# A change to a kernel

A Trainium2 kernel in raw Bass. Each change is traced through the code before it is run; then its result is given, and at the end why.

## The inputs

From the reference program:

~~~python
D_MODEL = 2048
BATCH = 1
SEQ = 256
DEPTH = 1
CHUNK = 64
N_META = 16
HEAD_DIM = 128
SB_HEADS = 8
FOX_HEADS = 8
SB_WIDTH = SB_HEADS * HEAD_DIM
FOX_WIDTH = FOX_HEADS * HEAD_DIM
MIX_WIDTH = SB_WIDTH + FOX_WIDTH
C_IN = 3 * SB_WIDTH + 4 * FOX_WIDTH + FOX_HEADS
Q_BLOCK = 128
PEER_HEADS = 8
PEER_TOPK = 16
N_KEYS = 128
N_EXPERTS = N_KEYS * N_KEYS
D_KEY = 256
PEER_BLOCK = 128
EPS = 1e-6
N_ATTN_HEADS = 8
ATTN_WIDTH = N_ATTN_HEADS * HEAD_DIM
MOBA_BLOCK = 256
MOBA_TOPK = 3
Q_CHUNK = 32
ROPE_THETA = 10000.0
SSM_WIDTH = D_MODEL // 2
SSM_GROUP = 16
SSM_GROUPS = SSM_WIDTH // SSM_GROUP
SSM_STATE = 64
FFN_HIDDEN = 5632
CONV_WIDTH = 3
N_BRANCHES = 2
N_MOD = 6
IN_WIDTH = 3 * ATTN_WIDTH + SSM_WIDTH + N_BRANCHES * D_MODEL
NEG_INF = -1e30
_drawn_inputs = setup_inputs
def setup_inputs(seed=0):
    out = dict(first_inputs(seed))
    for name, value in second_inputs(seed + 1).items():
        if name != "x":
            out[name + "_2"] = value
    return out
def setup_inputs(seed=0):
    import zlib
    import numpy as np
    out = dict(_drawn_inputs(seed))
    spreads = {}
    factors = {'fox_q_gain': 4.75,
     'fox_k_gain': 5.353,
     'sb_out_gain': 2.991,
     'fox_out_gain': 4.491,
     'norm_ffn': 2.714,
     'b_mod_2': 7.94,
     'norm1_g_2': 8.0,
     'q_norm_g_2': 8.0,
     'k_norm_g_2': 8.0,
     'ssm_lambda_re_2': 64.0,
     'ssm_lambda_im_2': 64.0,
     'ssm_log_dt_2': 64.0,
     'ssm_b_re_2': 64.0,
     'ssm_b_im_2': 64.0,
     'ssm_c_re_2': 64.0,
     'ssm_c_im_2': 64.0,
     'w_glu_2': 3.336,
     'b_glu_2': 196.793,
     'norm2_g_2': 8.0,
     'conv_b_2': 33.473}
    for name, (base, spread) in spreads.items():
        noise = np.random.default_rng([zlib.crc32(name.encode()), seed]).standard_normal(out[name].shape)
        drawn = base * np.exp(spread * noise) if base else spread * noise
        out[name] = __import__('jax').numpy.asarray(drawn.astype(out[name].dtype))
    for name, factor in factors.items():
        out[name] = (out[name] * factor).astype(out[name].dtype)
    return out
~~~

## The kernel

This version passes the check below. Parts that the changes do not touch are left out, as marked.

~~~python
from contextlib import ExitStack, contextmanager
import numpy as np
import concourse.bass as bass
from concourse import mybir
F32 = mybir.dt.float32
F32R = mybir.dt.float32r
I32 = mybir.dt.int32
U32 = mybir.dt.uint32
ALU = mybir.AluOpType
ACT = mybir.ActivationFunctionType
AX = mybir.AxisListType
P = 128
# ... lines 13 to 26 left out
N_SUB = 128
# ... lines 28 to 44 left out
STREAM = [("w_in", 112), ("w_out", 32), ("w_query", 32), ("peer_u", 256), ("peer_v", 256), ("w_in_2", 128),
          ("w_glu", 8), ("w_attn_br", 16), ("w_ssm_br", 16), ("w_out_2", 32), ("w_up", 176), ("w_down", 88)]
FIRST = {}
_n = 0
for _name, _halves in STREAM:
    FIRST[_name] = _n
# ... lines 51 to 53 left out
class Steps:
    def __init__(self, eng, sem):
        self.eng, self.sem, self.done, self.turn = eng, sem, 0, 0
    def link(self, ins):
        ins.then_inc(self.sem, 1)
        self.done += 1
        self.eng.wait_ge(self.sem, self.turn + self.done)
    @contextmanager
    def loop(self, turns, links, first=0):
        with self.eng.Fori(first, turns) as i:
            self.done -= first * links
            before, self.turn = self.done, i * links
            yield i
            assert self.done - before == links, (self.done - before, links)
            self.turn = 0
            self.done = before + links * turns
def quarter(q):
    return slice(q * HALF // 2, (q + 1) * HALF // 2)
def build(nc, d, out):
    ctx = ExitStack()
    with ctx:
# ... lines 75 to 149 left out
        ga = region(0, N_SUB, SEQ)
        TAIL = 88
        qx = region(TAIL * SEQ, 16, SEQ)
        sx = region((TAIL + 16) * SEQ, 2, 16, N_SUB)
# ... lines 154 to 204 left out
        x1_saved, x1_back, x0_again = sem("x1_saved"), sem("x1_back"), sem("x0_again")
# ... lines 206 to 234 left out
        sb_z, sb_soft, sb_vt, sb_v, sb_log, sb_after, sb_logw, sb_expw, sb_out, sb_free, sb_squared, sb_added, sb_summed = (
            sem("sb_" + n) for n in "z soft vt v log after logw expw out free squared added summed".split())
# ... lines 237 to 239 left out
        ma_staged, ma_scores, ma_v, ma_max, ma_exp, ma_p, ma_pt, ma_ptc, ma_out = (
            sem("ma_" + n) for n in "staged scores v max exp p pt ptc out".split())
# ... lines 242 to 246 left out
        row_ready, best_ready, best_exp, picks_done, picks_turned, picks_ready = (
            sem("pk_" + n) for n in "row best exp done turned ready".split())
        cols_hot, rows_hot, gates_done, gates_used, gelu_used = (
            sem("g_" + n) for n in "cols rows done used gelu".split())
# ... lines 251 to 253 left out
        ang_ready, sin_ready, rot_sq, swapped, rot_done = (sem("r_" + n) for n in "ang sin sq swapped done".split())
# ... lines 255 to 271 left out
        def _(sp):
# ... lines 273 to 276 left out
            for name, halves in STREAM:
                with sp.Fori(0, halves // RING) as g:
# ... lines 279 to 286 left out
        def _(pool):
# ... lines 288 to 307 left out
            with pool.Fori(0, MOD_EARLY) as part:
# ... lines 309 to 337 left out
            with pool.Fori(MOD_FIRST, N_MOD) as part:
# ... lines 339 to 342 left out
            pool.wait_ge(stage_lo, N_SUB)
# ... lines 344 to 350 left out
        def _(pe):
# ... lines 352 to 355 left out
            def dense(name, chunk0, width, turns=None, inputs=None):
                first, n = turns or (0, dict(STREAM)[name] // 8)
                if inputs is not None:
                    dense_turn(name, chunk0, width, first, inputs=inputs)
                    first += 1
                with pe.Fori(first, n) as g:
# ... lines 362 to 381 left out
            def dense_turn(name, chunk0, width, g, after=None, inputs=None, halves=None, shift=0):
                h0_ = FIRST[name]
                o = KEYS - width
                if True:
                    for c in range(4):
                        pe.wait_ge(banks_free, g * 4 + (chunk0 + c + 1))
                        for half in range(2):
                            for kc in range(8):
                                if kc % 4 == 0:
                                    pe.wait_ge(lo_ready, g * 16 + 2 * (RING + h0_ + 2 * c + half) + kc // 4 + 1)
                                    if inputs is not None and c == 0:
                                        pe.wait_ge(in_ready, inputs + 2 * half + kc // 4 + 1)
                                at_ = slice(kc * P, (kc + 1) * P)
                                hi, lo = (hhi[:, half * 8:, o:], hlo[:, half * 8:, o:]) if halves is None else halves[half]
                                last = three(PS[:, (c + shift) % 4, 0:width], whi[:, half, at_], wlo[:, half, at_], hi[:, kc, :], lo[:, kc, :],
                                             half == 0 and kc == 0, half == 1 and kc == 7)
                                if kc % 4 == 3:
                                    last.then_inc(quarters_used, 1)
                        if after is not None:
                            after(c)
            def dense_step(name, chunk0, c, inputs=None, width=SEQ):
# ... lines 403 to 405 left out
                for half in range(2):
                    for kc in range(8):
                        if kc % 4 == 0:
                            pe.wait_ge(lo_ready, 2 * (RING + h0_ + 2 * c + half) + kc // 4 + 1)
                            if inputs is not None:
                                pe.wait_ge(in_ready, inputs + 2 * half + kc // 4 + 1)
                        at_ = slice(kc * P, (kc + 1) * P)
                        last = three(PS[:, c % 2, 0:width], whi[:, half, at_], wlo[:, half, at_],
                                     hhi[:, half * 8 + kc, o:], hlo[:, half * 8 + kc, o:],
                                     half == 0 and kc == 0, half == 1 and kc == 7)
                        if kc % 4 == 3:
                            last.then_inc(quarters_used, 1)
            def dense_half(name, chunk0, base, hi=hhi[:, :, META:], lo=hlo[:, :, META:]):
                h0_ = FIRST[name]
                with pe.Fori(0, dict(STREAM)[name] // 8) as g:
                    for c in range(8):
                        pe.wait_ge(banks_free, g * 8 + (chunk0 + c + 1))
                        for kc in range(8):
                            if kc % 4 == 0:
                                pe.wait_ge(lo_ready, g * 16 + 2 * (RING + h0_ + c) + kc // 4 + 1)
                            at_ = slice(kc * P, (kc + 1) * P)
                            last = three(PS[:, (c + 2) % 4, 0:SEQ], whi[:, c % 2, at_], wlo[:, c % 2, at_],
                                         hi[:, base + kc, :], lo[:, base + kc, :], kc == 0, kc == 7)
                            if kc % 4 == 3:
                                last.then_inc(quarters_used, 1)
            def spread(name, turns, first, staged):
                h0_ = FIRST[name]
                def body(g, opening):
                    for b in range(4):
                        pe.wait_ge(stage_lo, g * 4 + (staged + b + 1))
                        for half in range(2):
                            if opening and b == 0 and half == 1:
                                pe.wait_ge(banks_free, 4 + 336 + 2 * FC)
                            for m in range(8):
                                if m % 4 == 0:
                                    pe.wait_ge(lo_ready, g * 16 + 2 * (RING + h0_ + 2 * b + half) + m // 4 + 1)
                                mm = half * 8 + m
                                at_ = slice(m * P, (m + 1) * P)
                                last = three(PS[:, (mm // 2 + 4) % 8, (mm % 2) * SEQ:(mm % 2 + 1) * SEQ], whi[:, half, at_],
                                             wlo[:, half, at_], hhi[:, b % 2, META:], hlo[:, b % 2, META:],
                                             opening and b == 0 and mm % 2 == 0, False, skip_group_check=True)
                                if m % 4 == 3:
                                    last.then_inc(quarters_used, 1)
                if first:
# ... lines 450 to 458 stand in the diff
                        for half in range(2):
                            for q in range(2):
                                pe.wait_ge(lo_ready, g * 16 + 2 * (RING + h0_ + 2 * b + half) + q + 1)
                                for t in range(2):
                                    o_ = slice(META + t * P, META + (t + 1) * P)
                                    bank = PS[:, t * 4 + half * 2 + q, :]
                                    pe.matmul(bank, hhi[:, b % 2, o_], whi[:, half, quarter(q)], start=opens, stop=False, skip_group_check=True)
                                    pe.matmul(bank, hhi[:, b % 2, o_], wlo[:, half, quarter(q)], start=False, stop=False, skip_group_check=True)
# ... lines 467 to 475 stand in the diff
                                     start=True, stop=True)
                last.then_inc(mod_summed, 1)
            pe.wait_ge(consts_ready, 2)
            for g in range(4):
                pe.wait_ge(squares, g + 1)
                for q in range(4):
                    last = pe.matmul(PS[32 * q:32 * q + 32, 7, 0:KEYS], ones[:, 0:32], sq0[:, 4 * g + q, :], start=g == 0, stop=g == 3)
            last.then_inc(sums_by_four, 1)
            pe.wait_ge(sums_kept, 1)
            pe.matmul(PS[:, 6, 0:KEYS], ones[:, :], rstd[:, 1, :], start=True, stop=True).then_inc(sums, 1)
            def fox_scores(h):
                pe.wait_ge(qk_ready, 2 * h + 2)
                pe.wait_ge(fa_ptc, 2 * h)
                for t in range(2):
                    n = META + P if t == 0 else KEYS
                    z = PS[:, 2, 0:n] if t == 0 else PS[:, 2, META + P:META + P + n]
                    pe.matmul(z, fox_q[:, h, META + t * P:META + (t + 1) * P], fox_k[:, h, 0:n], start=True, stop=False)
                    last = pe.matmul(z, ident[0:HEADS, h:h + 1].to_broadcast([HEADS, P]), negf[:, 0:n], start=False, stop=True)
                last.then_inc(fa_scores, 1)
            def fox_values_turned(h):
                pe.wait_ge(banks_free, 4 + 16 + h + 1)
                for k in range(2):
                    pe.transpose(PS[:, 3, k * P:(k + 1) * P], fox_v[:, h, META + k * P:META + (k + 1) * P], ident[:, :])
                pe.transpose(PS[0:META, 3, 2 * P:3 * P], fox_v[:, h, 0:META], ident[:, :]).then_inc(fa_vt, 1)
            def fox_weights_turned(h):
                pe.wait_ge(fa_p, h + 1)
                pe.wait_ge(fa_v, 2 * h + 2)
                second = META + P
                for k, at_ in enumerate((META, second + META, second + META + P)):
                    pe.transpose(PS[:, 2, k * P:(k + 1) * P], fox_P[:, at_:at_ + P], ident[:, :])
                for t, at_ in enumerate((0, second)):
                    last = pe.transpose(PS[0:META, 3, t * P:(t + 1) * P], fox_P[:, at_:at_ + META], ident[:, :])
                last.then_inc(fa_pt, 1)
# ... lines 509 to 599 left out
            for n in range(KC):
                pe.wait_ge(banks_free, 56 + n + 1)
                for half in range(2):
                    hi, lo = (fox_hi, fox_lo) if half == 0 else (hhi[:, 0:8, META:], hlo[:, 0:8, META:])
                    for kc in range(8):
                        if kc % 4 == 0:
                            pe.wait_ge(lo_ready, 2 * (RING + FIRST["w_out"] + 2 * n + half) + kc // 4 + 1)
                            if n == 0:
                                pe.wait_ge(in_ready, SPLITS["h"] + 2 * half + kc // 4 + 1)
                        at_ = slice(kc * P, (kc + 1) * P)
                        last = three(PS[:, (n + 2) % 4, 0:SEQ], whi[:, half, at_], wlo[:, half, at_], hi[:, kc, :], lo[:, kc, :],
                                     half == 0 and kc == 0, half == 1 and kc == 7)
# ... lines 612 to 614 left out
            sum_squares(sq0[:, :, META:], squares_mid, added_mid)
            dense("w_query", 72, SEQ, inputs=SPLITS["merged"])
            pe.wait_ge(banks_free, 4 + 88)
            pe.wait_ge(keys_in, 16)
            for n in range(8):
                t, q4 = n // 4, n % 4
                for k in range(4):
                    hp = q4 * 4 + k
                    last = pe.matmul(PS[:, n, k * P:(k + 1) * P], qx[:, hp, t * P:(t + 1) * P],
                                     keysx[:, hp * P:(hp + 1) * P], start=True, stop=True)
                last.then_inc(sx_done, 1)
            pe.wait_ge(sx_copied, 8)
            pe.wait_ge(modw_used, MOD_FIRST * KC + MOD_RING)
            dense_turn("peer_u", 88, SEQ, 0, lambda k: sum_mod(modmid, 4 * k, 4 * k + 4, 0, 7))
            dense("peer_u", 88, SEQ, (1, GATED // 4))
            pe.wait_ge(picks_done, 48)
            for n in range(6):
                pe.transpose(PS[:, 4 + n // 4, (n % 4) * P:(n % 4 + 1) * P], sel[:, n % 3, n // 3, :],
                             ident[:, :]).then_inc(picks_turned, 1)
            def gate_sums(bank, rows, cols):
                for k in range(4):
                    last = pe.matmul(PS[:, bank, k * P:(k + 1) * P], rows[:, k, :], cols[:, k, :], start=True, stop=True)
                last.then_inc(gates_done, 1)
            with pe.Fori(GATED // 4, N_SUB // 4) as g:
                def gates_beside(k):
                    pe.wait_ge(rows_hot, g * 4 + (k + 1 - GATED))
                    pe.wait_ge(cols_hot, g * 4 + (k + 1 - GATED))
                    pe.wait_ge(gates_used, g * 4 + (k + 1 - GATED))
                    gate_sums(4 + k, rows_one, cols_one)
                dense_turn("peer_u", 88, SEQ, g, gates_beside)
            for k in range(4):
                pe.wait_ge(rows_hot, BESIDE + min(k + 1, 2))
                pe.wait_ge(cols_hot, BESIDE + k + 1)
# ... lines 648 to 655 stand in the diff
                    for t in range(2):
# ... lines 657 to 662 stand in the diff
            last.then_inc(sums, 1)
            pe.wait_ge(modw_used, N_MOD * KC + MOD_RING)
            for n in range(5):
                sum_mod(modlate.rearrange("p a b -> p (a b)"), 8 * n, 8 * n + 8, 0, 7)
            def project(n):
                pe.wait_ge(bc_in[n % 2], 16 * (n // 2) + 16)
                pe.wait_ge(banks_free, 4 + 216 + n + 1)
                pe.wait_ge(bc_used, n)
                for q in range(4):
                    for part in range(2):
                        last = pe.matmul(PS[:, 2 + q, part * SEQ:(part + 1) * SEQ], bst[32 * q:32 * q + 32, n % 2, part, :],
                                         p2[32 * q:32 * q + 32, 24 + n, :], start=True, stop=True)
                last.then_inc(s5_bu, 1)
            def read_out(n):
                p, q_, ta, tb = s5_set[n % 2]
                pe.wait_ge(s5_x, n + 1)
                pe.wait_ge(s5_ys, n)
                for k, (part, of) in enumerate(((0, ta), (2, tb), (1, q_), (1, p))):
                    for q in range(4):
                        last = pe.matmul(PS[32 * q:32 * q + 32, 6, 0:SEQ], cc[:, part, 4 * n + q, :], of[:, q, :],
                                         start=k == 0, stop=k == 3)
                last.then_inc(s5_y, 1)
            def spread_two(r):
                if r == 0:
                    pe.wait_ge(head_rstd, 2)
                else:
                    pe.wait_ge(qk_ready, 16 + r)
                for k in range(2):
                    n = QK_ROUNDS[r] + k
                    last = pe.matmul(PS[:, 7, k * SEQ:(k + 1) * SEQ], spread_of(n),
                                     rstd[:, 0, 0:SEQ], start=True, stop=True)
                last.then_inc(head_wide, 1)
            def swap_two(r):
# ... lines 696 to 756 left out
            for c in range(64):
                dense_step("w_in_2", 216, c, SPLITS["h2"] if c == 0 else None)
# ... lines 759 to 768 left out
            def early_chunk(g, c):
                pe.wait_ge(banks_free, 336 + 4 * g + c + (3 if g == 0 and c < 2 else 1))
                for kc in range(KC):
                    half = kc // 8
                    if kc % 4 == 0:
                        pe.wait_ge(lo_ready, 2 * (RING + FIRST["w_up"] + 8 * g + 2 * c + half) + kc // 4 % 2 + 1)
# ... lines 775 to 777 left out
                    last = three(PS[:, c, 0:SEQ + 2], whi[:, half, at_], wlo[:, half, at_], early[:, 0, kc, 0:SEQ + 2],
# ... lines 779 to 788 left out
            spread("w_down", FC // 4, True, N_SUB)
        @block.scalar
        def _(sc):
# ... lines 792 to 800 left out
            def copy_out(name, chunk0, tiles, at, dst, func, width):
                with sc.Fori(0, tiles // 4) as g:
# ... lines 803 to 806 left out
            def copy_squares(name, dst, squares_to, width, turns=(0, 4)):
                with sc.Fori(*turns) as g:
# ... lines 809 to 816 left out
            def split_only(name, tiles):
                with sc.Fori(0, tiles // 4) as g:
                    for k in range(4):
                        split(g, FIRST[name], 2 * k + 2)
            def split_input(n, src, base, group, o, shift=None):
                for k in range(src.shape[1] // group):
                    sc.wait_ge(in_f32, n + k + 1)
                    if shift is not None:
# ... lines 825 to 830 left out
            def spread_in(name, turns, of, staged, last, lead=0, of_lead=None, beside=None):
                def body(g, end, of, to=None):
                    for k in range(4):
                        if not (end and k == 3):
                            sc.wait_ge(quarters_used, g * 16 + 2 * (PAIRS + FIRST[name] + 2 * k))
                            f(hhi[:, (k + 1) % 2, META:], to if to is not None and k == 3 else of(g * 4 + (k + 1)),
                              ACT.Copy).then_inc(stage_hi, 1)
                        if not (end and last and k == 3):
                            split(g, FIRST[name], 2 * k + 2)
                if lead:
                    f(hhi[:, 0, META:], of_lead(0), ACT.Copy).then_inc(stage_hi, 1)
                    with sc.Fori(0, lead - 1) as g:
                        body(g, False, of_lead)
                    body(lead - 1, False, of_lead, of(4 * lead))
                    sc.wait_ge(stage_lo, 4 * lead)
                    sc.dma_start(x2[:, :, :], d["x1"]).then_inc(x1_back, 16)
                if beside is not None:
                    for g in range(lead, 9):
                        body(g, False, of)
                        beside(g)
                    lead = 9
                with sc.Fori(lead, turns - 1) as g:
                    body(g, False, of)
                body(turns - 1, True, of)
# ... lines 855 to 868 left out
            def split_quarter(m, q):
                if q == 0:
                    sc.wait_ge(raw_in[m % RING], 16 * (m // RING + 1))
                sc.wait_ge(quarters_used, 2 * m + q + 1)
                f(whi[:, m % PAIRS, quarter(q)], raw[:, m % RING, quarter(q)], ACT.Copy).then_inc(hi_ready, 1)
            def split_half(m):
                for q in range(2):
                    split_quarter(m, q)
# ... lines 877 to 964 left out
            with sc.Fori(0, 4) as g:
# ... lines 966 to 980 left out
            def gelus(g, start, k):
                split(g, FIRST["peer_u"] + 2 * start, 2 * k + 2)
                sc.wait_ge(quarters_used, g * 16 + 2 * (PAIRS + FIRST["peer_u"] + 2 * (start + k + 1)))
                f(ga[:, g * 4 + (start + k), :], PS[:, k, 0:SEQ], ACT.Gelu).then_inc(banks_free, 1)
            def gelu_out(start, turns):
                with sc.Fori(0, turns) as g:
# ... lines 987 to 1000 left out
            with sc.Fori(0, 15) as u:
# ... lines 1002 to 1005 left out
            for c in range(GATED, N_SUB):
                b = c - GATED
                if b > 0:
                    sc.wait_ge(gates_done, b)
                for k in range(4):
                    i = f(rows_one[:, k, :], ramp[:, 0:P], ACT.Abs, scale=-1.0, bias=picked[:, 0, 4 * b + k:4 * b + k + 1])
                s.link(i)
                f(rows_one, rows_one, ACT.Relu, scale=-1.0, bias=1.0).then_inc(rows_hot, 1)
                split(0, FIRST["peer_u"], 2 * c + 2)
                sc.wait_ge(quarters_used, 2 * (PAIRS + FIRST["peer_u"] + 2 * (c + 1)))
                if b > 0:
                    if b > 1:
                        sc.wait_ge(gelu_used, b - 1)
                    f(scrap[:, 0:4 * b], PS[:, c % 4, 0:4 * b], ACT.Gelu)
                f(ga[:, c, 4 * b:], PS[:, c % 4, 4 * b:SEQ], ACT.Gelu).then_inc(banks_free, 1)
            sc.wait_ge(quarters_used, 2 * (PAIRS + FIRST["peer_v"]))
            for k in range(2):
                for t in range(4):
                    token = 4 * (BESIDE + k) + t
                    i = f(rows_end[:, k, t, :], ramp[:, 0:P], ACT.Abs, scale=-1.0, bias=picked[:, 0, token:token + 1])
                s.link(i)
                f(rows_end[:, k, :, :], rows_end[:, k, :, :], ACT.Relu, scale=-1.0, bias=1.0).then_inc(rows_hot, 1)
            sc.wait_ge(gates_used, 4 + SEQ // 4)
            def state_steps(g):
                if g == 4:
                    sc.wait_ge(x1_saved, 16)
                    sc.dma_start(convw, d["convw"]).then_inc(lam_in, 16)
                    sc.dma_start(posi, d["pos"]).then_inc(lam_in, 16)
                    sc.dma_start(lamp[:, 0:3, :], d["lam"]).then_inc(lam_in, 16)
                if g == 5:
                    sc.wait_ge(lam_in, 48)
                    f(lamp[:, 2, :], lamp[:, 2, :], ACT.Exp).then_inc(lam_a, 1)
                elif g == 7:
                    sc.wait_ge(lam_b, 1)
# ... lines 1040 to 1053 stand in the diff
                if n >= 2 and at == 0:
                    sc.wait_ge(s5_x, n - 1)
                if at < 2:
                    for q in (2 * at, 2 * at + 1):
                        i = f(s5_sin[n % 2][:, q, :], ramp[:, :], ACT.Copy, scale=lamp[:, 2, 4 * n + q:4 * n + q + 1])
                    if at == 1:
                        s.link(i)
                elif at == 2:
                    f(s5_cos[n % 2], s5_sin[n % 2], ACT.Copy, bias=ROUND).then_inc(s5_raw, 1)
            def sines(n, part, at):
                cos, sin = s5_cos[n % 2], s5_sin[n % 2]
                if part == 0 and at == 0:
                    sc.wait_ge(s5_angr, n + 1)
                    f(cos, sin, ACT.Sin, scale=PI_BELOW)
                elif part == 0 and at == 1:
                    s.link(f(sin, sin, ACT.Sin, scale=-2 * PI_BELOW))
                elif part == 1 and at == 0:
                    s.link(f(cos, cos, ACT.Square))
                elif part == 1 and at == 1:
                    f(cos, cos, ACT.Copy, scale=-2.0, bias=1.0).then_inc(s5_sinr, 1)
            def between(c, at):
                n, k = divmod(c, 5)
                if k == 1 and n < 8:
                    turns(n, at)
                if k in (3, 4) and n < 8:
                    sines(n, k - 3, at)
            def beside_in_2(c):
                if c == 1:
                    sc.wait_ge(in_ready, SPLITS["h3"])
                    sc.wait_ge(ang_ready, 1)
                    f(sinr, angr, ACT.Sin)
                    s.link(f(cosr, angr, ACT.Sin, scale=0.5))
                    f(cosr, cosr, ACT.Square).then_inc(sin_ready, 1)
                if c == 49:
# ... lines 1088 to 1108 left out
            for c in range(64):
                beside_in_2(c)
                for at in range(4):
                    split_quarter(FIRST["w_in_2"] + 2 * c + 2 + at // 2, at % 2)
# ... lines 1113 to 1115 left out
                sc.wait_ge(quarters_used, 2 * (PAIRS + FIRST["w_in_2"] + 2 * (c + 1)))
# ... lines 1117 to 1179 left out
            for c in range(EARLY + 4):
                split_quarter(FIRST["w_up"] + 2 * c + 2, 0)
                split_quarter(FIRST["w_up"] + 2 * c + 2, 1)
                if c % 2 == 1 and c >= 3:
                    silu(c - 2)
                split_quarter(FIRST["w_up"] + 2 * c + 3, 0)
# ... lines 1186 to 1193 left out
                split_quarter(FIRST["w_up"] + 2 * c + 3, 1)
# ... lines 1195 to 1212 left out
            with sc.Fori(EARLY // 4 + 1, 21) as g:
# ... lines 1214 to 1216 left out
            spread_in("w_down", FC // 4, lambda j: act[:, j, :], N_SUB, True)
        @block.vector
        def _(dv):
# ... lines 1220 to 1232 left out
            def split_only(name, tiles):
                with dv.Fori(0, tiles // 4) as g:
# ... lines 1235 to 1242 left out
            def spread_in(name, turns, of, staged, last, lead=0, of_lead=None, beside=None):
                def body(g, end, of, to=None, beside=None):
                    for k in range(4):
                        if not (end and k == 3):
                            dv.wait_ge(stage_hi, g * 4 + (staged + k + 2))
                            dv.tensor_tensor(hlo[:, (k + 1) % 2, META:],
                                             to if to is not None and k == 3 else of(g * 4 + (k + 1)), hhi[:, (k + 1) % 2, META:],
                                             ALU.subtract).then_inc(stage_lo, 1)
                        if not (end and last and k == 3):
                            split(g, FIRST[name], 2 * k + 2)
                        if beside is not None:
                            beside(g, k)
                if lead:
                    dv.wait_ge(stage_hi, staged + 1)
                    dv.tensor_tensor(hlo[:, 0, META:], of_lead(0), hhi[:, 0, META:], ALU.subtract).then_inc(stage_lo, 1)
                    with dv.Fori(0, lead - 1) as g:
                        body(g, False, of_lead)
                    body(lead - 1, False, of_lead, of(4 * lead))
                if beside is not None:
                    for g in range(lead, turns - 1):
                        body(g, False, of, None, beside)
                else:
                    with dv.Fori(lead, turns - 1) as g:
                        body(g, False, of)
                body(turns - 1, True, of)
            def normalise(turn, width, x, h, group0, gain, shift=None, bank=7):
# ... lines 1269 to 1280 left out
                def low(k):
                    dv.wait_ge(in_hi, group0 + k + 1)
                    if shift is None:
# ... lines 1284 to 1338 left out
            def split_quarter(m, q):
                dv.wait_ge(hi_ready, 2 * m + q + 1)
                dv.tensor_tensor(wlo[:, m % PAIRS, quarter(q)], raw[:, m % RING, quarter(q)],
                                 whi[:, m % PAIRS, quarter(q)], ALU.subtract).then_inc(lo_ready, 1)
            def split_half(m):
                for q in range(2):
                    split_quarter(m, q)
# ... lines 1346 to 1458 left out
            with dv.Fori(0, 4) as g:
# ... lines 1460 to 1477 left out
            with s.loop(16, 27) as u:
                low(u, 0)
                dv.wait_ge(row_ready, u + 1)
                for side, v in ((0, v1), (1, v2)):
                    a = st[:, side * N_SUB:(side + 1) * N_SUB]
                    b = st2[:, side * N_SUB:(side + 1) * N_SUB]
# ... lines 1484 to 1533 left out
            with dv.Fori(16, GATED // 4) as g:
# ... lines 1535 to 1550 left out
            def apply_gates(b, made):
                dv.wait_ge(gates_done, b + 1)
                of = PS[:, 4 + b % 4, :].rearrange("p (t j) -> p j t", t=4)
                i = dv.tensor_tensor(ga[:, 0:made, 4 * b:4 * b + 4], ga[:, 0:made, 4 * b:4 * b + 4], of[:, 0:made, :], ALU.mult)
                if made < N_SUB:
                    i = dv.tensor_copy(ga[:, made:, 4 * b:4 * b + 4], of[:, made:, :])
                i.then_inc(gates_used, 1)
            def gate_late(c):
                n = 4 * (c - GATED)
                dv.wait_ge(gates_used, 4 + c - GATED)
                dv.tensor_tensor(ga[:, c, 0:n], ga[:, c, 0:n], scrap[:, 0:n], ALU.mult).then_inc(gelu_used, 1)
            for c in range(GATED, N_SUB):
# ... lines 1563 to 1572 left out
            dv.wait_ge(quarters_used, 2 * (PAIRS + FIRST["peer_v"]))
# ... lines 1574 to 1581 left out
            gate_late(N_SUB - 1)
            apply_gates(BESIDE - 1, N_SUB)
            dv.wait_ge(gelu_used, BESIDE - 1)
            for k in range(4):
                apply_gates(BESIDE + k, N_SUB)
# ... lines 1587 to 1592 left out
            def beside_values(g, k):
                if g == 6 and k == 3:
                    dv.wait_ge(lam_a, 1)
                    link(dv.tensor_tensor(mag, lr, dt, ALU.mult))
                    link(dv.tensor_tensor(phi, li, dt, ALU.mult))
                    link(dv.tensor_scalar(t[0], phi, INV_2PI, None, ALU.mult))
                    reduce_angle(phi, t[0]).then_inc(lam_b, 1)
                if g == 8 and k == 3:
                    dv.wait_ge(lam_c, 3)
                    link(dv.tensor_tensor(t[0], sh, sh, ALU.mult))
                    link(dv.tensor_tensor(t[0], t[0], mag, ALU.mult))
                    link(dv.tensor_scalar(t[1], mag, -1.0, None, ALU.add))
                    link(dv.scalar_tensor_tensor(t[0], t[0], -2.0, t[1], ALU.mult, ALU.add))
                    link(dv.tensor_tensor(t[1], mag, sn, ALU.mult))
                    link(dv.tensor_tensor(t[2], lr, lr, ALU.mult))
                    link(dv.tensor_tensor(t[3], li, li, ALU.mult))
                    link(dv.tensor_tensor(t[2], t[2], t[3], ALU.add))
                    link(dv.reciprocal(t[3], t[2]))
                    link(dv.tensor_tensor(cre, t[0], lr, ALU.mult))
                    link(dv.tensor_tensor(t[2], t[1], li, ALU.mult))
                    link(dv.tensor_tensor(cre, cre, t[2], ALU.add))
                    link(dv.tensor_tensor(cre, cre, t[3], ALU.mult))
                    link(dv.tensor_tensor(cim, t[1], lr, ALU.mult))
                    link(dv.tensor_tensor(t[2], t[0], li, ALU.mult))
                    link(dv.tensor_tensor(cim, cim, t[2], ALU.subtract))
                    link(dv.tensor_tensor(cim, cim, t[3], ALU.mult))
                    link(dv.tensor_scalar(dt, phi, INV_2PI, None, ALU.mult))
                    dv.memset(small[:, 26:27], 0.0).then_inc(s5_lam, 1)
                if 14 <= g < 30 and k < 3:
                    part, kc = divmod(3 * (g - 14) + k, KC)
                    acc, row = modlate[:, part, :], modring_late[:, kc % MOD_RING, :]
                    part += MOD_FIRST
                    dv.wait_ge(modw_in[kc % MOD_RING], part * (KC // MOD_RING * 16) + (kc // MOD_RING + 1) * 16)
                    dv.wait_ge(modw_used, part * KC + kc + MOD_RING)
                    if kc == 0:
                        i = dv.tensor_scalar(acc, row, small[:, 8:9], None, ALU.mult)
# ... lines 1629 to 1645 stand in the diff
            def coefficients(c):
                if c == 1:
                    dv.wait_ge(c_in, 16)
                    dv.tensor_tensor(cc[:, 0, :, :], cr, across(cre), ALU.mult)
                    dv.tensor_tensor(cc[:, 1, :, :], cr, across(cim), ALU.mult)
                    dv.tensor_tensor(ct[:, 0, :, :], ci, across(cim), ALU.mult)
                elif c == 2:
                    link(dv.tensor_tensor(ct[:, 1, :, :], ci, across(cre), ALU.mult))
                elif c == 3:
                    dv.tensor_tensor(cc[:, 2, :, :], ct[:, 0, :, :], cc[:, 0, :, :], ALU.subtract)
                    dv.tensor_tensor(cc[:, 0, :, :], cc[:, 0, :, :], ct[:, 0, :, :], ALU.subtract)
                else:
                    link(dv.scalar_tensor_tensor(cc[:, 1, :, :], cc[:, 1, :, :], -1.0, ct[:, 1, :, :], ALU.mult, ALU.subtract))
            def turns_left(n):
                sin, cos = s5_sin[n % 2], s5_cos[n % 2]
                dv.wait_ge(s5_raw, n + 1)
                dv.scalar_tensor_tensor(sin, cos, -ROUND, sin, ALU.add, ALU.subtract).then_inc(s5_angr, 1)
            bre, bim = PS[:, 2:6, 0:SEQ], PS[:, 2:6, SEQ:]
            def scan_step(n, k, at):
                cos, sin = s5_cos[n % 2], s5_sin[n % 2]
                p, q_, ta, tb = s5_set[n % 2]
                decay = lambda q: mag[:, 4 * n + q:4 * n + q + 1].to_broadcast([P, SEQ])
                if k == 0 and at == 0:
                    if n >= 2:
                        dv.wait_ge(s5_y, n - 1)
                    dv.wait_ge(s5_sinr, n + 1)
                    dv.wait_ge(s5_bu, n + 1)
                    dv.tensor_tensor(p, cos, bre, ALU.mult)
                elif k == 0 and at == 1:
                    dv.tensor_tensor(ta, sin, bim, ALU.mult)
                elif k == 0 and at == 2:
                    link(dv.tensor_tensor(q_, cos, bim, ALU.mult))
                elif k == 1 and at == 0:
                    dv.tensor_tensor(tb, sin, bre, ALU.mult).then_inc(bc_used, 1)
# ... lines 1680 to 1785 left out
            for c in range(64):
                beside_in_2(c)
                for at in range(4):
                    split_quarter(FIRST["w_in_2"] + 2 * c + 2 + at // 2, at % 2)
# ... lines 1790 to 1818 left out
            for k in range(16):
                split_quarter(FIRST["w_ssm_br"] + k + 2, 0)
                if k < 15:
                    split_quarter(FIRST["w_ssm_br"] + k + 2, 1)
# ... lines 1823 to 1834 left out
            split_quarter(FIRST["w_ssm_br"] + 17, 1)
# ... lines 1836 to 1877 left out
            for c in range(EARLY + 4):
                split_quarter(FIRST["w_up"] + 2 * c + 2, 0)
                split_quarter(FIRST["w_up"] + 2 * c + 2, 1)
# ... lines 1881 to 1890 left out
                split_quarter(FIRST["w_up"] + 2 * c + 3, 0)
                if 5 <= c < 5 + KC:
                    low_part(c - 5)
                split_quarter(FIRST["w_up"] + 2 * c + 3, 1)
# ... lines 1895 to 1901 left out
            def up_turn(g, end=False):
                for k in range(4):
                    if end and k == 3:
                        dv.wait_ge(stage_hi, N_SUB + 1)
# ... lines 1906 to 1920 left out
            spread_in("w_down", FC // 4, lambda j: act[:, j, :], N_SUB, True)
# ... lines 1922 to 1928 left out
def kernel(x, meta_tokens, norm_mix, w_in, b_forget, fox_q_gain, fox_k_gain, sb_out_gain, fox_out_gain, w_out,
           norm_ffn, peer_w_query, peer_sub_keys, peer_u, peer_v, c_2, positions_2, w_mod_2, b_mod_2, norm1_g_2,
           w_in_2, q_norm_g_2, k_norm_g_2, ssm_lambda_re_2, ssm_lambda_im_2, ssm_log_dt_2, ssm_b_re_2, ssm_b_im_2,
# ... lines 1932 to 1945 left out
    half = P // 2
    freq = (np.float32(10000.0) ** (-np.arange(half, dtype=np.float32) / np.float32(half))).astype(np.float32)
# ... lines 1948 to 1961 left out
    a["keys"] = np.asarray(peer_sub_keys)[0].reshape(16 * N_SUB, P).T
    a["peer_u"] = np.asarray(peer_u)[0]
    a["peer_u"] = a["peer_u"].reshape(N_SUB, N_SUB, 2, 8, P).transpose(1, 2, 4, 3, 0).reshape(-1, P, HALF)
    a["peer_v"] = np.asarray(peer_v)[0].reshape(N_SUB, N_SUB, D).transpose(1, 0, 2)
    a["peer_v"] = rows_of(np.roll(a["peer_v"], 16, axis=0))
    a["w_mod"] = np.asarray(w_mod_2)[0].reshape(KC, P, N_MOD, D).transpose(2, 0, 1, 3).reshape(N_MOD * KC, P, D)
    order = list(range(24, 32)) + list(range(24)) + list(range(32, 64))
    a["w_in_2"] = chunks(np.asarray(w_in_2)[0].reshape(D, 64, P)[:, order].reshape(D, 64 * P))
# ... lines 1970 to 1978 left out
    lam.append(np.repeat(np.asarray(ssm_log_dt_2)[0].reshape(32, 2), half, axis=1).T)
    a["lam"] = np.stack(lam, axis=1)
    s5_b = np.zeros((8, 4, 2, 16, 2, 2, half), np.float32)
    s5_c = np.zeros((8, 2, half, 2, 4, 2, 16), np.float32)
    for part, (b, c) in enumerate(((ssm_b_re_2, ssm_c_re_2), (ssm_b_im_2, ssm_c_im_2))):
        b = np.asarray(b)[0].reshape(8, 4, 2, half, 16)
        c = np.asarray(c)[0].reshape(8, 4, 2, 16, half)
# ... lines 1986 to 2001 left out
~~~

## The check

Each version is built for the chip and then run in the instruction-level simulator with its race detector on. The run must end, and the outputs must be finite and agree with the reference within bounds. A version can fail by a data race, a semaphore race, a deadlock, NaN or inf, wrong values, a read of memory that it has not written, or a refusal by the build. The simulator fills memory that was never written with NaN and refuses most reads of bytes that still belong to an earlier tile.

## Change 1, to the kernel above

~~~diff
--- before.py
+++ after.py
@@ -450,9 +450,9 @@
                     body(0, True)
                 with pe.Fori(1 if first else 0, turns) as g:
                     body(g, False)
-            def spread_tokens(name, turns, staged):
+            def spread_tokens(name, turns, staged, closing):
                 h0_ = FIRST[name]
-                def body(g, opening):
+                def body(g, opening, after=None):
                     for b in range(4):
                         opens = opening and b == 0
                         pe.wait_ge(stage_lo, g * 4 + (staged + b + 1))
@@ -467,9 +467,12 @@
                                     last = pe.matmul(bank, hlo[:, b % 2, o_], whi[:, half, quarter(q)], start=False,
                                                      stop=False, skip_group_check=True)
                                 last.then_inc(quarters_used, 1)
+                                if after is not None and b == 3:
+                                    after(2 * half + q)
                 body(0, True)
-                with pe.Fori(1, turns) as g:
+                with pe.Fori(1, turns - 1) as g:
                     body(g, False)
+                body(turns - 1, False, closing)
             def sum_mod(acc, n0, n1, at, bank=6):
                 for n in range(n0, n1):
                     last = pe.matmul(PS[:, bank, at + n:at + n + 1], acc[:, n * P:(n + 1) * P], ones[:, 0:1],
@@ -648,8 +651,7 @@
                 pe.wait_ge(gates_used, BESIDE + k + 1)
                 gate_sums(4 + k, rows_end[:, k, :, :], cols_end[:, k, :, :])
             pe.wait_ge(gates_used, 4 + SEQ // 4)
-            spread_tokens("peer_v", N_SUB // 4, 0)
-            for q in range(4):
+            def turn_sums(q):
                 pe.wait_ge(acc_copied_a, q + 1)
                 pe.wait_ge(acc_copied_v, q + 1)
                 for c in range(4 * q, 4 * q + 4):
@@ -657,6 +659,12 @@
                         last = pe.transpose(PS[:, (c // 2 % 2) * 4 + q, (c % 2) * SEQ + t * P:(c % 2) * SEQ + (t + 1) * P],
                                             acc_t[:, t, c * P:(c + 1) * P], ident[:, :])
                 last.then_inc(acc_turned, 1)
+            def turn_sums_behind(done):
+                if done > 0:
+                    turn_sums(done - 1)
+                if done == 3:
+                    turn_sums(3)
+            spread_tokens("peer_v", N_SUB // 4, 0, turn_sums_behind)
             for c in range(KC):
                 pe.wait_ge(squares_pv, c // 4 + 1)
                 last = pe.matmul(PS[:, 0, 0:SEQ], ones[:, :], sqb[:, c, :], start=c == 0, stop=c == KC - 1)
@@ -1040,14 +1048,26 @@
                     f(lamp[:, 3, :], lamp[:, 3, :], ACT.Exp).then_inc(lam_c, 1)
                     f(lam_sin, lamp[:, 4, :], ACT.Sin).then_inc(lam_c, 1)
                     f(lam_sinh, lamp[:, 4, :], ACT.Sin, scale=0.5).then_inc(lam_c, 1)
-            spread_in("peer_v", N_SUB // 4, lambda j: ga[:, j - 16, :], 0, False, 4, lambda j: ga[:, j + 112, :], state_steps)
+            spread_in("peer_v", N_SUB // 4, lambda j: ga[:, j - 16, :], 0, True, 4, lambda j: ga[:, j + 112, :], state_steps)
             sc.wait_ge(modw_used, N_MOD * KC + MOD_RING)
-            for q in range(4):
+            def sums_out(q):
                 sc.wait_ge(quarters_used, 2 * (PAIRS + FIRST["w_in_2"]) - 3 + q)
                 f(acc_t[:, 0, q * 512:(q + 1) * 512], PS[:, q, :], ACT.Copy).then_inc(acc_copied_a, 1)
-            for q in range(4):
+            def square_four(q):
                 sc.wait_ge(x2_ready, q + 1)
                 f(sqb[:, 4 * q:4 * q + 4, :], x2[:, 4 * q:4 * q + 4, :], ACT.Square).then_inc(squares_pv, 1)
+            sums_out(0)
+            split_quarter(FIRST["w_in_2"], 0)
+            sums_out(1)
+            split_quarter(FIRST["w_in_2"], 1)
+            sums_out(2)
+            split_quarter(FIRST["w_in_2"] + 1, 0)
+            square_four(0)
+            sums_out(3)
+            split_quarter(FIRST["w_in_2"] + 1, 1)
+            square_four(1)
+            square_four(2)
+            square_four(3)
             root(3)
             split_input(SPLITS["h2"], h2b, 0, 4, META, lambda c: mod[:, c:c + 1])
             def turns(n, at):
@@ -1629,17 +1649,29 @@
                     else:
                         i = dv.scalar_tensor_tensor(acc, row, small[:, 8 + kc:9 + kc], acc, ALU.mult, ALU.add)
                     i.then_inc(modw_used, 1)
-            spread_in("peer_v", N_SUB // 4, lambda j: ga[:, j - 16, :], 0, False, 4, lambda j: ga[:, j + 112, :], beside_values)
-            for q in range(4):
+            spread_in("peer_v", N_SUB // 4, lambda j: ga[:, j - 16, :], 0, True, 4, lambda j: ga[:, j + 112, :], beside_values)
+            def sums_out(q):
                 dv.wait_ge(quarters_used, 2 * (PAIRS + FIRST["w_in_2"]) - 3 + q)
                 move(acc_t[:, 1, q * 512:(q + 1) * 512], PS[:, 4 + q, :]).then_inc(acc_copied_v, 1)
-            dv.wait_ge(x1_back, 16)
-            for q in range(4):
+            def add_four(q):
                 dv.wait_ge(acc_turned, q + 1)
                 for a in range(2):
                     part = x2[:, 4 * q + 2 * a:4 * q + 2 * a + 2, :]
                     i = dv.tensor_tensor(part, part, PS[:, 4 * a + q, :].rearrange("p (b t) -> p b t", b=2), ALU.add)
                 i.then_inc(x2_ready, 1)
+            sums_out(0)
+            split_quarter(FIRST["w_in_2"], 0)
+            sums_out(1)
+            split_quarter(FIRST["w_in_2"], 1)
+            dv.wait_ge(x1_back, 16)
+            add_four(0)
+            sums_out(2)
+            split_quarter(FIRST["w_in_2"] + 1, 0)
+            add_four(1)
+            sums_out(3)
+            add_four(2)
+            add_four(3)
+            split_quarter(FIRST["w_in_2"] + 1, 1)
             normalise(3, SEQ, x2, h2b, SPLITS["h2"], lambda c: gmod[:, c:c + 1], lambda c: mod[:, c:c + 1], 0)
             across = lambda v: v.unsqueeze(2).to_broadcast([P, 32, 32])
             cr, ci = cst[:, 0, :, :], cst[:, 1, :, :]
~~~

### Trace

1. The diff, hunk by hunk.
 - PE `spread_tokens`: new argument `closing`. The body calls `after(2 * half + q)` when `b == 3`, and the last turn is peeled out of the `Fori`.
 - PE `turn_sums(q)`: the old loop body becomes a function, called through `turn_sums_behind`. It touches `acc_copied_a`, `acc_copied_v`, `acc_t`, banks q and 4+q, and `acc_turned`.
 - Scalar: `spread_in(..., True, ...)` drops the last split. Four explicit `split_quarter` calls on `w_in_2` halves 0 and 1 are woven between `sums_out` and `square_four`. They touch `raw`, `whi`, `hi_ready`, `acc_t[:, 0]`, `sqb`, `squares_pv`.
 - Vector: the mirror change, touching `wlo`, `lo_ready`, `acc_t[:, 1]`, `x2`, `x2_ready`. `x1_back` is now waited for after two splits.

2. Numbers. `FIRST["peer_v"]` is 112+32+32+256 = 432, and `FIRST["w_in_2"]` is 688. There are 32 turns of 8 halves. `whi[:, half, ...]` beside `m % PAIRS` gives PAIRS = 2, and `split_quarter(m, q)` waits for `2 * m + q + 1`, so `quarters_used` carries an offset of 4. After all of `peer_v` it is 4 + 1376 = 1380. `sums_out(q)` waits for 2·690 − 3 + q = 1377 + q. These are the four quarters of turn 31, b = 3, in the order (half, q) = (0,0), (0,1), (1,0), (1,1).

3. Does the peeling keep the trips? `body(0, True)`, then `Fori(1, 31)` for turns 1 to 30, then `body(31, False, closing)`: 32 turns. The stage wait in turn 31, b = 3 is 31·4 + 4 = 128. A middle turn, 15, has `after=None` and is unchanged. With Python integers the peeled `lo_ready` wait is the same expression. The count is intact.

4. Are the right splits removed and put back? With `end and last and k == 3` the call `split(31, 432, 8)` is skipped. It named halves 432 + 248 + 8 = 688 and 689. The replacements are `FIRST["w_in_2"]` and `FIRST["w_in_2"] + 1`, quarters 0 and 1 each, on both engines in the order 688.0, 688.1, 689.0, 689.1. The later loop opens at `2 * c + 2`, half 690. None is missing or doubled, so `hi_ready` and `lo_ready` keep their numbering. At k = 2 halves 686 and 687 are still split, and these feed b = 3.

5. Can a `whi` quarter be overwritten while PE reads it? Scalar `split_quarter(688, 0)` waits for 1377, which the last matmul of half 686, quarter 0 posts. 688.1 waits for 1378, 689.0 for 1379, 689.1 for 1380. The Trainium skill's TensorE page states that matmuls complete in program order, so an increment on the last matmul covers the others of its quarter. Vector writes `wlo` only after `hi_ready`, which follows that same wait. The overwriting is ordered.

6. Banks of the closing turn. The quarter with index d = 2·half + q writes banks d (t = 0) and 4+d (t = 1).
 - d = 0: banks 0 and 4 finish at 1377. Scalar copies bank 0, Vector copies bank 4. PE goes on to banks 1 and 5.
 - d = 1: posts 1378, then `turn_sums(0)` waits for both copies to reach 1 and transposes into `(c // 2 % 2) * 4 + 0`, banks 0 and 4.
 - d = 2: banks 2 and 6, 1379, then `turn_sums(1)` into banks 1 and 5.
 - d = 3: banks 3 and 7, 1380, then `turn_sums(2)` and `turn_sums(3)`.

 Does a transpose hit a sum not yet copied? Each waits for `acc_copied_a` and `acc_copied_v` at q + 1, so both banks have been read. Does its bit clearing disturb an open sum? The PSUM page limits that to one bank, and banks d > q are not touched by `turn_sums(q)`.

7. Can two engines meet in a bank? `add_four(0)` reads banks 0 and 4 after `acc_turned` 1; PE is then in 2/6, 1/5 or later. Scalar may be reading 1 or 2. `add_four(1)` reads 1 and 5 after `acc_turned` 2; PE is in 3/7 or 2/6, Scalar in bank 3. `add_four(2)` and `add_four(3)` read 2/6 and 3/7 after counts 3 and 4. The square sums go to bank 0 after `squares_pv` 1, which follows `x2_ready` 1 and so `add_four(0)`'s last instruction; Vector's queue is strict FIFO, as the PSUM page says. `sum_mod` in bank 7 follows the matmuls that waited for `squares_pv` 4, behind `add_four(3)`. Every pair is separated.

8. Does the new weave close a cycle? By hand:
 - PE posts 1377 and 1378, then blocks on the copies reaching 1. Scalar reaches `sums_out(0)` after the `modw_used` wait. Vector's own increments for g = 14 to 29 (48 of them) bring that count, and they precede its final body.
 - Vector `sums_out(0)`, then split 688.0 needing `hi_ready` from Scalar's next instruction. Scalar goes on to `sums_out(1)` and 688.1 at 1378, already posted.
 - PE runs `turn_sums(0)`, posts 1379, waits for copies at 2; both exist. Vector's `x1_back` comes from Scalar's DMA in the lead, long before. `add_four(0)` has `acc_turned` 1.
 - Scalar's `sums_out(2)`, 689.0 at 1379, then `square_four(0)` needing `x2_ready` 1, which Vector gives before `sums_out(2)`. No return edge.
 - PE `turn_sums(1)`, d = 3, 1380, `turn_sums(2)` with copies at 3. Scalar `sums_out(3)` and 689.1; Vector `add_four(1)`, `sums_out(3)`.
 - `turn_sums(3)` has copies at 4. Vector `add_four(2)`, `add_four(3)`, then 689.1, whose `hi_ready` Scalar posts without waiting for `x2_ready` above 1. Scalar's remaining squares need 2, 3 and 4, all posted.

 The chain runs to the end. `raw` for 688 and 689 reuses slots freed by older `lo_ready` counts.

9. What moved earlier in time? Formerly Scalar's and Vector's last split waited for 1380 before `sums_out(0)`. Now `acc_t` is written from 1377 and `sqb` from `x2_ready` 1, while PE may still read `hhi[:, 1]`, `hlo[:, 1]`, `whi` and `wlo` for later quarters. Could `acc_t` or `sqb` lie over those? Their allocation lines are left out. If either lies in the `ga` range, the `ga` rows there are free: PE's b = 3 wait for `stage_lo` 128 precedes 1377, so every `ga` row has been staged on both engines. An overlap of the first four `sqb` tiles with what `turn_sums(1)` reads of `acc_t` would already have met those unordered reads in the printed old order. An overlap with `hhi` or `hlo` cannot be excluded from the printed lines, but nothing printed shows one.

10. Operands and names. Scalar and Vector read PSUM and write SBUF; the transposes are the former ones. `turn_sums` sets its own `last`. `add_four(q)` touches distinct `x2` parts, after `x1_back`. Scalar's squares wait for the matching `x2_ready`. `split_quarter` is already called with integers on both engines.

11. Weighing. No printed line gives a race, a cycle, a missing split or a clobbered bank. The riskiest new access is the transposes into banks 0 and 4 while the last sums still accumulate. It is closed by `pe.wait_ge(acc_copied_a, q + 1)` with its `acc_copied_v` twin. The residual risk is the unseen placement of `sqb` and `acc_t`, where a data race would be met first. The forecast is a pass.

Verdict before the run: it passes the check (chance of passing: 84 in 100).

### Result

The version passed the check. It also gave the right result on a Trainium2 chip.

## Why change 1 passed

A near version deadlocked:

~~~text
DeadlockException: Deadlock detected!
simulate(): machine quiescent with 11 timeline(s) still parked — deadlock:
  Core 0: ACT waits for PE, PE waits for ACT.
  The program has branches, so an instruction said to be still to come may never run.
  Core 0: ACT is stuck at I-18441 (Activation, kernel.py:808): quarters_used (Sem106) is 1378 and must be >= 1379. PE I-7224 (Matmult, kernel.py:467) would add 1, but comes 14 instructions after I-7209, where PE is stuck; 529 more instructions would add to it.
[cut]
~~~

From that version to this one:

~~~diff
--- before.py
+++ after.py
@@ -1049,5 +1049,5 @@
                     f(lam_sin, lamp[:, 4, :], ACT.Sin).then_inc(lam_c, 1)
                     f(lam_sinh, lamp[:, 4, :], ACT.Sin, scale=0.5).then_inc(lam_c, 1)
-            spread_in("peer_v", N_SUB // 4, lambda j: ga[:, j - 16, :], 0, False, 4, lambda j: ga[:, j + 112, :], state_steps)
+            spread_in("peer_v", N_SUB // 4, lambda j: ga[:, j - 16, :], 0, True, 4, lambda j: ga[:, j + 112, :], state_steps)
             sc.wait_ge(modw_used, N_MOD * KC + MOD_RING)
             def sums_out(q):
@@ -1058,8 +1058,12 @@
                 f(sqb[:, 4 * q:4 * q + 4, :], x2[:, 4 * q:4 * q + 4, :], ACT.Square).then_inc(squares_pv, 1)
             sums_out(0)
+            split_quarter(FIRST["w_in_2"], 0)
             sums_out(1)
+            split_quarter(FIRST["w_in_2"], 1)
             sums_out(2)
+            split_quarter(FIRST["w_in_2"] + 1, 0)
             square_four(0)
             sums_out(3)
+            split_quarter(FIRST["w_in_2"] + 1, 1)
             square_four(1)
             square_four(2)
@@ -1646,5 +1650,5 @@
                         i = dv.scalar_tensor_tensor(acc, row, small[:, 8 + kc:9 + kc], acc, ALU.mult, ALU.add)
                     i.then_inc(modw_used, 1)
-            spread_in("peer_v", N_SUB // 4, lambda j: ga[:, j - 16, :], 0, False, 4, lambda j: ga[:, j + 112, :], beside_values)
+            spread_in("peer_v", N_SUB // 4, lambda j: ga[:, j - 16, :], 0, True, 4, lambda j: ga[:, j + 112, :], beside_values)
             def sums_out(q):
                 dv.wait_ge(quarters_used, 2 * (PAIRS + FIRST["w_in_2"]) - 3 + q)
@@ -1657,12 +1661,16 @@
                 i.then_inc(x2_ready, 1)
             sums_out(0)
+            split_quarter(FIRST["w_in_2"], 0)
             sums_out(1)
+            split_quarter(FIRST["w_in_2"], 1)
             dv.wait_ge(x1_back, 16)
             add_four(0)
             sums_out(2)
+            split_quarter(FIRST["w_in_2"] + 1, 0)
             add_four(1)
             sums_out(3)
             add_four(2)
             add_four(3)
+            split_quarter(FIRST["w_in_2"] + 1, 1)
             normalise(3, SEQ, x2, h2b, SPLITS["h2"], lambda c: gmod[:, c:c + 1], lambda c: mod[:, c:c + 1], 0)
             across = lambda v: v.unsqueeze(2).to_broadcast([P, 32, 32])
~~~

The change could most easily have broken at the staging of `w_in_2`. PE now stops inside the last `peer_v` turn. After the second closing quarter (`quarters_used` 1378), `turn_sums(0)` waits for `acc_copied_a` and `acc_copied_v` to reach 1, so nothing before the copies may need 1379.

In the near version `spread_in` had `last` False. Its final body split halves 688 and 689 before `sums_out(0)`, and 689's first quarter waits for `2 * m + q + 1` = 1379. The message shows this: ACT stuck with `quarters_used` 1378, needing 1379, and PE stuck 14 instructions before the matmul that adds it. It also says that PE waits for ACT without naming the count. In the code, between posting 1378 and posting 1379, PE waits for `acc_copied_a`, `acc_copied_v` and `lo_ready`, and of these only `acc_copied_a`, in `turn_sums(0)`, comes from Scalar.

Passing True skips that split through `if not (end and last and k == 3)`. The four `split_quarter` calls go behind the copies that free PE: 689.0 comes after `sums_out(2)`, which itself needs 1379.

Vector needs the same move, because its `wlo` split waits for `hi_ready` and would hold back `acc_copied_v`; Scalar's move alone was not run.

The rule comes from the code: an in-order engine must not wait, ahead of its copy, for a count that PE posts after waiting for that copy. The simulator and the chip run both came out right.

The trace in hindsight. The forecast was right. Step 8 decided it, walking 1377 to 1380 against the copies, with step 4 accounting for the moved splits; neither says that splits ahead of `sums_out(0)` would hang.

Step 7's conclusion stands, since `add_four(1)` reads banks 1 and 5.

Step 8's "freed by older `lo_ready` counts" rested on left-out loader lines, and step 9's placement of `acc_t` and `sqb` on left-out allocations. The pass shows no race or hang there on the simulated run. The recounts 432, 688, 1380, 128 and 48 hold.

To carry over. When work that waits for an engine's copy is moved inside the producer's last turn, list every wait that stands before that copy on the copying engines, look-ahead splits included. None may need a count that the producer posts only after its own wait.
